# A change to a kernel

A Trainium2 kernel in Tile for eight cores. Each change is traced through the code before it is run; then its result is given, and at the end why.

## The inputs

From the reference program:

~~~python
D_MODEL = 1024
BATCH = 1
SEQ = 512
DEPTH = 2
GRID_W = 64
CTX_LEN = 256
N_MIXERS = 2
HGRN_HEAD_DIM = 128
HGRN_HEADS = D_MODEL // HGRN_HEAD_DIM
CHUNK = 64
CONV_WIDTH = 3
D_FF = 4 * D_MODEL
N_REC_LAYERS = (DEPTH + N_MIXERS - 1) // N_MIXERS
N_CONV_LAYERS = DEPTH // N_MIXERS
EPS = 1e-6
kernel_name = 'hybrid_hgrn2_shortconv_dit'
_first_inputs = setup_float32
_narrow_inputs = setup_float32
_drawn_inputs = setup_float32
def setup_float32(seed: int = 0) -> dict:
    key = jax.random.key(0)
    ks = jax.random.split(key, 19)
    nrm = jax.random.normal
    f32 = jnp.float32
    d = D_MODEL
    return {
        'x': nrm(ks[0], (BATCH, SEQ, d), f32),
        'c': nrm(ks[1], (BATCH, d), f32),
        'ctx': nrm(ks[2], (BATCH, CTX_LEN, d), f32),
        'c_ctx': nrm(ks[3], (d,), f32),
        'ada_w': nrm(ks[4], (DEPTH, d, 6 * d), f32) * (0.5 * d ** -0.5),
        'ada_b': 0.02 * nrm(ks[5], (DEPTH, 6 * d), f32),
        'norm1': 1.0 + 0.02 * nrm(ks[6], (DEPTH, d), f32),
        'norm2': 1.0 + 0.02 * nrm(ks[7], (DEPTH, d), f32),
        'norm_f': 1.0 + 0.02 * nrm(ks[8], (d,), f32),
        'mlp_w1': nrm(ks[9], (DEPTH, d, D_FF), f32) * d ** -0.5,
        'mlp_w2': nrm(ks[10], (DEPTH, D_FF, d), f32) * D_FF ** -0.5,
        'hgrn_w_in': nrm(ks[11], (N_REC_LAYERS, d, 5 * d), f32) * d ** -0.5,
        'hgrn_lb': nrm(ks[12], (2, N_REC_LAYERS, d), f32),
        'hgrn_gnorm': 1.0 + 0.02 * nrm(ks[13], (N_REC_LAYERS, d), f32),
        'hgrn_w_out': nrm(ks[14], (N_REC_LAYERS, d, d), f32) * d ** -0.5,
        'conv_w_in': nrm(ks[15], (N_CONV_LAYERS, d, 3 * d), f32) * d ** -0.5,
        'conv_w': nrm(ks[16], (N_CONV_LAYERS, CONV_WIDTH, d), f32) * CONV_WIDTH ** -0.5,
        'conv_b': 0.02 * nrm(ks[17], (N_CONV_LAYERS, d), f32),
        'conv_w_out': nrm(ks[18], (N_CONV_LAYERS, d, d), f32) * d ** -0.5,
    }
def setup_float32(seed=0):
    import zlib
    import numpy as np
    out = dict(_first_inputs(seed))
    spreads = {}
    factors = {}
    for name, (base, spread) in spreads.items():
        noise = np.random.default_rng([zlib.crc32(name.encode()), seed]).standard_normal(out[name].shape)
        drawn = base * np.exp(spread * noise) if base else spread * noise
        out[name] = __import__('jax').numpy.asarray(drawn.astype(out[name].dtype))
    for name, factor in factors.items():
        out[name] = (out[name] * factor).astype(out[name].dtype)
    return out
def setup_float32(seed=0):
    out = dict(_narrow_inputs(seed))
    wider = {'ctx': 12.0,
     'c_ctx': 12.0,
     'norm1': 5.23,
     'norm2': 4.9,
     'norm_f': 3.4,
     'hgrn_gnorm': 12.0,
     'conv_b': 11.34}
    for name, times in wider.items():
        mean = out[name].mean()
        out[name] = (mean + times * (out[name] - mean)).astype(out[name].dtype)
    return out
def setup_float32(seed=0):
    import zlib
    import numpy as np
    out = dict(_drawn_inputs(seed))
    spreads = {}
    factors = {}
    for name, (base, spread) in spreads.items():
        noise = np.random.default_rng([zlib.crc32(name.encode()), seed]).standard_normal(out[name].shape)
        drawn = base * np.exp(spread * noise) if base else spread * noise
        out[name] = __import__('jax').numpy.asarray(drawn.astype(out[name].dtype))
    for name, factor in factors.items():
        out[name] = (out[name] * factor).astype(out[name].dtype)
    return out
def setup_inputs():
    return {k: jnp.asarray(v).astype(jnp.bfloat16) for k, v in setup_float32(0).items()}
~~~

## The kernel

This version passes the check below. Parts that the changes do not touch are left out, as marked.

~~~python
import ml_dtypes
import numpy as np
from concourse import bass, mybir
ALL = ("core_a", "core_b", "hbm")
AF = mybir.ActivationFunctionType
ALU = mybir.AluOpType
BF = mybir.dt.bfloat16
F32 = mybir.dt.float32
I32 = mybir.dt.int32
GROUPS = [list(range(8))]
EPS = 1e-6
STREAMS = ((0, 128), (128, 256), (384, 128))
def constants():
    t, u = np.arange(128)[:, None], np.arange(128)[None, :]
    h = 64 * (u // 64)
    mats = [
        t == u,
        t <= u, t >= u,
        1.0 * (t <= u) - (t <= h + 31), 1.0 * (t >= u) - (t >= h + 32),
        t > u, t < u,
        np.ones((128, 128)),
    ]
    return np.concatenate([np.asarray(m, np.float32) for m in mats], axis=1).astype(ml_dtypes.bfloat16)
def input_shard_spec():
    return {}
def kernel(tc, ins, outs):
# ... lines 27 to 30 left out
    def gate(dma, on):
        tc.add_manual_dep(
            dma.ins, on.ins.name,
            mybir.DependencyInfo(mybir.DependencyClass.Sync, mybir.DependencyReason.DATA),
            reason="load order",
        )
    with tc.sbuf_pool(name="w", bufs=1) as wp, \
            tc.psum_pool(name="ps", bufs=8) as pp:
        def psum(name, dt=F32, shape=(128, 512)):
            return pp.tile(list(shape), dt, name=name, tag="ps")
        ga_cm = tc.sbuf_pool(name="gla", bufs=1)
        ap = ga_cm.__enter__()
        xt = ap.tile([128, 6, 1024], BF, name="xt")
        xsrc = ins["x"][0].rearrange("(t p) d -> p t d", p=128)
        csrc = ins["ctx"][0].rearrange("(t p) d -> p t d", p=128)
        ada0 = wp.tile([128, 8, 256], BF, name="ada0")
        cst = wp.tile([128, 8, 128], BF, name="cst")
        cc = wp.tile([128, 2, 8], BF, name="cc")
# ... lines 49 to 55 left out
        ident, ones = cst[:, 0, :], cst[:, 7, :]
        RC, RD, RM = (cst[:, 1, :], cst[:, 2, :]), (cst[:, 3, :], cst[:, 4, :]), (cst[:, 5, :], cst[:, 6, :])
        vec = wp.tile([128, 40], BF, name="vec")
        vf = wp.tile([128, 40], F32, name="vf")
# ... lines 60 to 63 left out
        epst = wp.tile([128, 1], F32, name="epst")
        nc.vector.memset(epst[:], EPS)
        zer = wp.tile([128, 64], BF, name="zer")
        nc.vector.memset(zer[:], 0.0)
        ones8 = wp.tile([128, 128], BF, name="ones8")
        nc.gpsimd.memset(ones8[:], 0.0)
        nc.gpsimd.memset(ones8[0:8, :], 1.0)
        brow = [wp.tile([128, 512], BF, name=f"brow{l}") for l in range(2)]
# ... lines 72 to 74 left out
        for s, (lo, T) in enumerate(STREAMS):
            allps.append([wp.tile([128, T], BF, name=f"n{i}p_{s}") for i in range(3)])
# ... lines 77 to 79 left out
        for s, (lo, T) in enumerate(STREAMS):
            cxs.append(wp.tile([128, T // 64, 66], BF, name=f"cx{s}"))
            nc.gpsimd.memset(cxs[s][:], 0.0)
        scs, q1z = [], []
        for d in range(2):
            sc = wp.tile([128, 4, 128], BF, name=f"scs{d}")
            nc.gpsimd.memset(sc[:], 0.0)
            scs.append(sc)
            qz = wp.tile([128, 8, 64], BF, name=f"q1z{d}")
# ... lines 89 to 92 left out
        wf = wp.tile([128, 512], BF, name="wf")
        nc.vector.memset(wf[:], 0.0)
        def fill(n, cols=512):
            pf = psum("fill")
            for _ in range(n):
                nc.tensor.matmul(pf[:, 0:cols], lhsT=wf[:, 0:128], rhs=wf[:, 0:cols], start=True, stop=True)
        win = wp.tile([128, 8, 5, 128], BF, name="win")
# ... lines 100 to 102 left out
        ss = wp.tile([128, 6], F32, name="ss")
        rst = wp.tile([128, 6], F32, name="rst")
        hT = ap.tile([128, 8, 768], BF, name="hT")
        def squares(t, act):
            junk = ap.tile([128, 1024], BF, name="junk", bufs=2)
            if act:
                nc.scalar.activation(junk[:], xt[:, t, :], AF.Square, accum_out=ss[:, t:t + 1])
            else:
                nc.vector.scalar_tensor_tensor(out=junk[:], in0=xt[:, t, :], scalar=1.0, in1=xt[:, t, :],
                                               op0=ALU.mult, op1=ALU.mult, accum_out=ss[:, t:t + 1])
        squares(1, False)
        sil_e = wp.tile([128, 16], F32, name="sil_e")
        sil_l = wp.tile([128, 16], F32, name="sil_l")
# ... lines 116 to 118 left out
        sil = wp.tile([128, 8, 2], BF, name="sil")
# ... lines 120 to 122 left out
        def project(i):
            pz = psum("pz", shape=(128, 2, 256))
            for t in range(2):
                tok = slice(256 * i + 128 * t, 256 * i + 128 * t + 128)
                for k in range(8):
                    nc.tensor.matmul(pz[:, t, :], lhsT=hT[:, k, tok], rhs=win[:, k, 0:2, :].rearrange("p j n -> p (j n)"), start=k == 0, stop=k == 7)
            return pz
        def rms(i):
            sl = slice(2 * i, 2 * i + 2)
            nc.scalar.activation(rst[:, sl], ss[:, sl], AF.Ln, scale=1.0 / 1024, bias=epst[:])
            nc.scalar.activation(rst[:, sl], rst[:, sl], AF.Exp, scale=-0.5)
            for t in range(2 * i, 2 * i + 2):
                nc.vector.tensor_scalar(out=xt[:, t, :], in0=xt[:, t, :], scalar1=rst[:, t:t + 1], scalar2=None, op0=ALU.mult)
        def turned(i):
            pts = [psum("pt", dt=BF, shape=(128, 4, 256)) for _ in range(2)]
            for dt in range(8):
                for t in range(2):
                    nc.tensor.transpose(pts[dt // 4][:, dt % 4, 128 * t:128 * t + 128], xt[:, 2 * i + t, 128 * dt:128 * dt + 128], ident)
            return pts
        def modulated(i, pts):
            for dt in range(8):
                o, src, w = hT[:, dt, 256 * i:256 * i + 256], pts[dt // 4][:, dt % 4, :], i // 2
                if dt < 4:
                    nc.scalar.activation(o, src, AF.Identity, scale=am[:, dt, w:w + 1], bias=all1t[:, dt, w:w + 1])
                else:
                    nc.vector.tensor_scalar(out=o, in0=src, scalar1=am[:, dt, w:w + 1], scalar2=all1t[:, dt, w:w + 1],
                                            op0=ALU.mult, op1=ALU.add)
# ... lines 150 to 154 left out
        own1 = wp.tile([128, 2, 2], F32, name="own1")
        own1_i = nc.vector.tensor_tensor(out=own1[:], in0=psa[:], in1=vf[:, 0:2].unsqueeze(2).broadcast_to([128, 2, 2]), op=ALU.add)
        all1 = wp.tile([128, 8, 4], F32, name="all1")
# ... lines 158 to 168 left out
        am = wp.tile([128, 8, 2], F32, name="am")
# ... lines 170 to 198 left out
        adaR = [wp.tile([128, 8, 512], BF, name="adaR0"), wp.tile([128, 8, 768], BF, name="adaR1")]
        def load_ada(l):
            n = (512, 768)[l]
            src = ins["ada_w"][l].rearrange("(p k) n -> p k n", k=8)[:, :, bass.ds(pid * n + 2048 * (1 - l), n)]
            for i in range(2 + l):
                ks = slice(4 * i, 4 * i + 4) if l == 0 else slice((0, 3, 6)[i], (3, 6, 8)[i])
                nc.sync.dma_start(out=adaR[l][:, ks, :], in_=src[:, ks, :])
        load_ada(0)
        taps = wp.tile([128, 3, 128], BF, name="taps")
        for j in range(3):
            nc.gpsimd.tensor_scalar(out=taps[:, j, :], in0=ident, scalar1=vf[:, 16 + j:17 + j], scalar2=None, op0=ALU.mult)
        xo = wp.tile([128, 4, 128], BF, name="xo")
        nc.sync.dma_start(out=xo[:], in_=xsrc[:, :, own])
        held = {}
        def load(name, shape, pairs):
            tl = wp.tile(shape, BF, name=name)
            held[name] = [nc.sync.dma_start(out=o, in_=i) for o, i in pairs(tl)]
            return tl
        wo = load("wo", [128, 8, 128], lambda tl: [(tl[:], ins["hgrn_w_out"][0].rearrange("(k p) n -> p k n", p=128)[:, :, own])])
        def load_mlp(l):
            w1 = load(f"w1_{l}", [128, 8, 512], lambda tl: [
                (tl[:, 4 * i:4 * i + 4, :], ins["mlp_w1"][l].rearrange("(k p) n -> p k n", p=128)[:, 4 * i:4 * i + 4, bass.ds(pid * 512, 512)])
                for i in range(2)])
            w2 = load(f"w2_{l}", [128, 4, 1024], lambda tl: [
                (tl[:, 2 * i:2 * i + 2, :], ins["mlp_w2"][l][bass.ds(pid * 512, 512), :].rearrange("(k p) n -> p k n", p=128)[:, 2 * i:2 * i + 2, :])
                for i in range(2)])
            return w1, w2
        mlp_w = [load_mlp(0)]
# ... lines 227 to 231 left out
        gn = ap.tile([128, 6, 2, 128], BF, name="gn")
        kk = ap.tile([128, 6, 2, 128], BF, name="kk")
        for i in range(3):
            pz = pz0 if i == 0 else project(i)
            e = ap.tile([128, 2, 256], F32, name="ze", bufs=2)
# ... lines 237 to 240 left out
            nc.vector.tensor_scalar(out=kk[:, 2 * i:2 * i + 2, :, :].rearrange("p t d n -> p t (d n)"), in0=e[:],
                                    scalar1=-1.0, scalar2=1.0, op0=ALU.mult, op1=ALU.add)
        def project_t(j, name, lo, T):
            px = psum(name + "x", shape=(128, T))
            for k in range(8):
                nc.tensor.matmul(px[:], lhsT=win[:, k, j, :], rhs=hT[:, k, lo:lo + T], start=k == 0, stop=k == 7)
            return px
        def sigmoid(px, name):
            e = ap.tile([128, 512], F32, name=name + "e")
            nc.scalar.activation(e[:], px[:], AF.Exp, scale=-1.0)
            nc.scalar.activation(e[:], e[:], AF.Ln, bias=1.0)
            sg = ap.tile([128, 512], BF, name=name + "s")
            nc.scalar.activation(sg[:], e[:], AF.Exp, scale=-1.0)
            return sg
        def times(px, sg, sl, name):
            o = ap.tile([128, sl.stop - sl.start], BF, name=name)
            nc.vector.tensor_tensor(out=o[:], in0=px[:, sl], in1=sg[:, sl], op=ALU.mult)
            return o
        qx = project_t(3, "q", 0, 512)
        qs = times(qx, sigmoid(qx, "q"), slice(0, 512), "qo")
        EARLY, LATE = (0, 64), (64, 0)
        ORDER = ([0, 1, 2, 3], [3, 2, 1, 0])
        def decays(d):
# ... lines 264 to 275 left out
            A1 = ap.tile([128, 4, 128], BF, name=f"A1{d}")
            A2 = ap.tile([128, 4, 128], BF, name=f"A2{d}")
            Aq = ap.tile([128, 4, 128], BF, name=f"Aq{d}")
            Ak = ap.tile([128, 4, 128], BF, name=f"Ak{d}")
# ... lines 280 to 283 left out
            dec = ap.tile([128, 2, 4], F32, name=f"dec{d}")
# ... lines 285 to 288 left out
            k1 = ap.tile([128, 4, 128], BF, name=f"k1{d}")
            nc.vector.tensor_tensor(out=k1[:], in0=pkt[:], in1=A2[:], op=ALU.mult)
            ko = ap.tile([128, 4, 64], BF, name=f"ko{d}")
            nc.vector.tensor_tensor(out=ko[:], in0=k1[:, :, early:early + 64], in1=dec[:, 1, :].unsqueeze(2).broadcast_to([128, 4, 64]), op=ALU.mult)
            k2 = ap.tile([128, 4, 128], BF, name=f"k2{d}")
            nc.gpsimd.tensor_tensor(out=k2[:], in0=kk[:, 0:4, d, :], in1=Ak[:], op=ALU.mult)
            q3 = qs[:].rearrange("p (t s) -> p t s", s=128)
            q1 = ap.tile([128, 4, 128], BF, name=f"q1{d}")
            nc.vector.tensor_tensor(out=q1[:], in0=q3, in1=A1[:], op=ALU.mult)
            hz = slice(32, 64) if d == 0 else slice(0, 32)
            nc.vector.tensor_copy(q1z[d][:, :, hz], q1[:].rearrange("p t (h s) -> p (t h) s", s=64)[:, :, hz])
            q2 = ap.tile([128, 4, 128], BF, name=f"q2{d}")
            nc.gpsimd.tensor_tensor(out=q2[:], in0=q3, in1=Aq[:], op=ALU.mult)
            return dec, k1, ko, k2, q1, q2
        pec = psum("pec", shape=(128, 2, 2, 128))
        for d in range(2):
            first, second = (4, 5) if d == 0 else (5, 4)
            nc.tensor.matmul(pec[:, d, first - 4, :], lhsT=RM[d], rhs=gn[:, first, d, :], start=True, stop=False)
            nc.tensor.matmul(pec[:, d, first - 4, :], lhsT=ones, rhs=gn[:, second, d, :], start=False, stop=True)
            nc.tensor.matmul(pec[:, d, second - 4, :], lhsT=RM[d], rhs=gn[:, second, d, :], start=True, stop=True)
        Ec = ap.tile([128, 2, 2, 128], BF, name="Ec")
        nc.scalar.activation(Ec[:], pec[:], AF.Exp, scale=-1.0)
        k2c = ap.tile([128, 2, 2, 128], BF, name="k2c")
        nc.vector.tensor_tensor(out=k2c[:], in0=Ec[:], in1=kk[:, 4:6, :, :].rearrange("p t d n -> p d t n"), op=ALU.mult)
        vT = ap.tile([128, 6, 128], BF, name="vT")
        def values(tiles, name):
            pv = psum(name, shape=(128, len(tiles), 128))
            for i, t in enumerate(tiles):
                for k in range(8):
                    nc.tensor.matmul(pv[:, i, :], lhsT=hT[:, k, 128 * t:128 * t + 128], rhs=win[:, k, 2, :], start=k == 0, stop=k == 7)
            nc.vector.tensor_copy(vT[:, tiles[0]:tiles[-1] + 1, :], pv[:])
# ... lines 320 to 323 left out
        own2 = wp.tile([128, 4], F32, name="own2"), wp.tile([128, 6], F32, name="own2b")
        all2 = wp.tile([128, 8, 4], F32, name="all2"), wp.tile([128, 8, 6], F32, name="all2b")
        fab = [t[:].rearrange("p r j -> p (r j)") for t in all2]
        mods = wp.tile([128, 10], F32, name="mods")
        scl = wp.tile([128, 3], F32, name="scl")
        shf = wp.tile([128, 3, 8], BF, name="shf")
        g2s = wp.tile([128, 2, 8], BF, name="g2s")
        psrs = [None, None]
        def ada_rest(l, lo=0, hi=None):
            n = (4, 6)[l]
            if lo == 0:
                psrs[l] = psum(f"psr{l}", shape=(128, n))
            psr = psrs[l]
            for i in range(lo, hi or 8 * n):
                j, k = divmod(i, 8)
                nc.tensor.matmul(psr[:, j:j + 1], lhsT=adaR[l][:, k, 128 * j:128 * j + 128], rhs=sil[:, k, 0:1], start=k == 0, stop=k == 7)
            if hi:
                return
            r = nc.vector.tensor_tensor(out=own2[l][:], in0=psr[:], in1=vf[:, 2 + 4 * l:6 + 6 * l], op=ALU.add)
            with tc.collective(replica_groups=GROUPS, shared_outs=[all2[l][:]], sems=1) as col:
                inc = col.remote_dma_broadcast_einops(all2[l][:], own2[l][:], remote_sem=col.sems[0], repeat="R p f -> S p R f")
                col.wait_inc(col.sems[0], inc, acquire=[all2[l][:]])
            return r
        def modulations(l):
            nc.vector.tensor_copy(mods[:, 4 * l:4 + 6 * l].unsqueeze(2), fab[l].rearrange("p (j r) -> p j r", r=8)[:, :, bass.ds(pid, 1)])
            for i, j, n in ((0, 2, 14),) if l == 0 else ((1, 5, 13), (2, 8, 15)):
                nc.vector.tensor_scalar(out=scl[:, i:i + 1], in0=mods[:, j:j + 1], scalar1=1.0, scalar2=vf[:, n:n + 1], op0=ALU.add, op1=ALU.mult)
            for i, lo in ((0, 8),) if l == 0 else ((1, 0), (2, 24)):
                nc.vector.tensor_copy(shf[:, i, :], fab[l][:, lo:lo + 8])
            if l == 1:
                nc.vector.tensor_copy(g2s[:, 0, :], fab[l][:, 40:48])
                nc.vector.tensor_tensor(out=g2s[:, 1, :], in0=fab[l][:, 40:48], in1=g2s[:, 0, :], op=ALU.subtract)
        def shift_bias(i, w, n, name):
            pb = psum(name, shape=(128, n))
            for j in range(n):
                for k in range(8):
                    nc.tensor.matmul(pb[:, j:j + 1], lhsT=w(k, j), rhs=shf[:, i, k:k + 1], start=k == 0, stop=k == 7)
            b = wp.tile([128, n], F32, name=name + "b")
            nc.vector.tensor_copy(b[:], pb[:])
            return b
        bias_ps = [None, None]
        def mlp_bias(l, ks=range(8)):
            if ks[0] == 0:
                bias_ps[l] = psum("pb", shape=(128, 512))
            for k in ks:
                nc.tensor.matmul(bias_ps[l][:], lhsT=shf[:, 2 * l, k:k + 1].broadcast_to([128, 128]), rhs=mlp_w[l][0][:, k, :], start=k == 0, stop=k == 7)
            if ks[-1] == 7:
                nc.scalar.activation(brow[l][0:1, :], bias_ps[l][0:1, :], AF.Copy)
        gx = project_t(4, "g", 0, 512)
        gsg = sigmoid(gx, "g")
        dve = tc.manual_schedule(engines={mybir.EngineType.DVE})
        dve.__enter__()
        Sbs, Ss, pus = [], [], []
        for d in range(2):
            pu = psum(f"pu{d}", shape=(128, 4, 128))
            for i in range(2):
                nc.tensor.matmul(pu[:, 0, :], lhsT=k2c[:, d, i, :], rhs=vT[:, 4 + i, :], start=i == 0, stop=i == 1)
            for i in range(3):
                t = ORDER[d][i]
                nc.tensor.matmul(pu[:, 1 + i, :], lhsT=dk[d][3][:, t, :], rhs=vT[:, t, :], start=True, stop=True)
            S = ap.tile([128, 4, 128], F32, name=f"S{d}")
            nc.scalar.activation(S[:, 0, :], pu[:, 0, :], AF.Copy)
            Ss.append(S)
            pus.append(pu)
        for i in range(3):
            for d in range(2):
                t = ORDER[d][i]
                nc.vector.scalar_tensor_tensor(out=Ss[d][:, i + 1, :], in0=Ss[d][:, i, :], scalar=dk[d][0][:, 0, t:t + 1],
                                               in1=pus[d][:, i + 1, :], op0=ALU.mult, op1=ALU.add)
        for d in range(2):
            Sb = ap.tile([128, 4, 128], BF, name=f"Sb{d}")
            nc.gpsimd.tensor_copy(Sb[:], Ss[d][:])
            Sbs.append(Sb)
        for d in range(2):
# ... lines 398 to 400 left out
            for t in range(4):
                for half in range(2):
                    for b in range(2):
                        r = 64 * half + 32 * b
                        cs = slice(64 * half, 64 * half + 64)
                        rhs = q1[:, t, cs] if b == d else q1z[d][:, 2 * t + half, :]
                        nc.tensor.matmul(psc[r:r + 32, t, cs], lhsT=k1[:, t, r:r + 32], rhs=rhs, start=True, stop=True, tile_position=(0, r))
                es, ls = slice(early, early + 64), slice(late, late + 64)
                nc.tensor.matmul(psc[es, t, ls], lhsT=ko[:, t, :], rhs=q1[:, t, ls], start=True, stop=True, tile_position=(0, early))
                nc.tensor.matmul(psc[ls, t, es], lhsT=k1[:, t, ls], rhs=zer[:], start=True, stop=True, tile_position=(0, late))
            nc.vector.copy_predicated(out=scs[d][:], mask=RC[d].bitcast(mybir.dt.uint16).unsqueeze(1).broadcast_to([128, 4, 128]), data=psc[:])
        act = tc.manual_schedule(engines={mybir.EngineType.Activation})
        act.__enter__()
        SL = [slice(lo, lo + T) for lo, T in STREAMS]
        gs = [times(gx, gsg, SL[0], "go0"), None, None]
        ada_rest(0, 0, 8)
        pos = [psum(f"po{s}", shape=(128, T)) for s, (lo, T) in enumerate(STREAMS)]
        chunk = [(s, slice(u, u + 128)) for s, (lo, T) in enumerate(STREAMS) for u in range(0, T, 128)]
        for d in range(2):
            if d == 1:
                ada_rest(0, 8, 20)
            for t, (s, cols) in enumerate(chunk):
                nc.tensor.matmul(pos[s][:, cols], lhsT=vT[:, t, :], rhs=scs[d][:, t, :], start=d == 0 and cols.start == 0, stop=False, skip_group_check=True)
        ob = wp.tile([128, 512], BF, name="ob")
        ogs = [wp.tile([128, T], F32, name=f"og{s}") for s, (lo, T) in enumerate(STREAMS)]
        orss = [wp.tile([128, T], F32, name=f"ors{s}") for s, (lo, T) in enumerate(STREAMS)]
        pms = [None] * 3
        def readout_sum(s):
            T = STREAMS[s][1]
            osq = ap.tile([128, T], BF, name=f"osq{s}")
            nc.scalar.activation(osq[:], pos[s][:], AF.Square)
            pms[s] = psum("pm", shape=(128, T))
            nc.tensor.matmul(pms[s][:], lhsT=ones, rhs=osq[:], start=True, stop=True)
        def readout_gate(s):
            nc.vector.scalar_tensor_tensor(out=ogs[s][:], in0=pos[s][:], scalar=vf[:, 20:21], in1=gs[s][:], op0=ALU.mult, op1=ALU.mult)
        def readout_rms(s):
            nc.scalar.activation(orss[s][:], pms[s][:], AF.Ln, scale=1.0 / 128, bias=epst[:])
            nc.scalar.activation(orss[s][:], orss[s][:], AF.Exp, scale=-0.5)
        def readout_end(s):
            nc.vector.tensor_tensor(out=ob[:, SL[s]], in0=ogs[s][:], in1=orss[s][:], op=ALU.mult)
        def states(ts):
            for t in ts:
                s, cols = chunk[t]
                for d in range(2):
                    nc.tensor.matmul(pos[s][:, cols], lhsT=Sbs[d][:, ORDER[d].index(t), :], rhs=dk[d][5][:, t, :], start=False, stop=d == 1, skip_group_check=True)
        xT = wp.tile([128, 512], F32, name="xT")
        states([0, 1, 2])
        readout_sum(0)
        readout_gate(0)
        states([3])
        gs[1] = times(gx, gsg, SL[1], "go1")
        ada_rest(0, 20)
        readout_sum(1)
        readout_rms(0)
        readout_end(0)
        readout_gate(1)
        readout_rms(1)
        readout_end(1)
        modulations(0)
        pxo = psum("pxo", dt=BF, shape=(128, 512))
        for t in range(4):
            nc.tensor.transpose(pxo[:, 128 * t:128 * t + 128], xo[:, t, :], ident)
        gs[2] = times(gx, gsg, SL[2], "go2")
        readout_sum(2)
        nc.scalar.activation(xT[:], pxo[:], AF.Copy)
        readout_gate(2)
        readout_rms(2)
        act.__exit__(None, None, None)
        ada_rest(1)
        mlp_bias(0, range(0, 3))
        ga_cm.__exit__(None, None, None)
        st_cm = tc.sbuf_pool(name="streams", bufs=1, reuse_waits="tile")
        ap = st_cm.__enter__()
        class Stream:
            def __init__(self, s, lo, T):
                self.s, self.lo, self.T, self.TT, self.G, self.cx = s, lo, T, T // 128, 256 // T, cxs[s]
            def tile(self, shape, dt, name, tag=None):
                return (wp if tag == "full1" else ap).tile(shape, dt, name=f"{name}_{self.s}", tag=f"{tag or name}_{self.s}")
        def exchange(st, pairs, form):
            with tc.collective(replica_groups=GROUPS, shared_outs=[d for d, _, _ in pairs], sems=len(pairs), stream=f"s{st.s}") as col:
                incs = [col.remote_dma_broadcast_einops(d, src, remote_sem=col.sems[i], **{form: pat}) for i, (d, src, pat) in enumerate(pairs)]
                for i, (d, _, _) in enumerate(pairs):
                    col.wait_inc(col.sems[i], incs[i], acquire=[d])
        def gather(st, name, src, tag):
            full = st.tile([128, 8, st.T], BF, name, tag)
            exchange(st, [(full[:], src, "R p f -> S p R f")], "repeat")
            return full
        def linear(ps, w, src):
            n = len(src)
            for k in range(n):
                nc.tensor.matmul(ps, lhsT=w(k), rhs=src[k], start=k == 0, stop=k == n - 1)
        def as_row(cols, row):
            n = len(cols)
            pw = psum("row", shape=(128, n, 128))
            for j in range(n):
                for i, col in enumerate(cols[j]):
                    nc.tensor.matmul(pw[:, j, :], lhsT=col.broadcast_to([128, 128]), rhs=ident, start=i == 0 and j == 0,
                                     stop=i == len(cols[j]) - 1, skip_group_check=True)
            nc.scalar.activation(row.rearrange("p (j n) -> p j n", n=128), pw[:], AF.Copy)
        g2row = wp.tile([128, 1024], F32, name="g2row")
        nfrow = wp.tile([128, 128], F32, name="nfrow")
        def gate_row(h):
            as_row([[g2s[:, i, j:j + 1] for i in range(2)] for j in range(4 * h, 4 * h + 4)], g2row[:, 512 * h:512 * h + 512])
        def gate_weights(ks, after):
            for k in ks:
                w = mlp_w[1][1][:, k, 0:512]
                gate(nc.vector.tensor_tensor(out=w, in0=w, in1=g2row[:, 0:512], op=ALU.mult), after)
        def mean_sq(st):
            pr = psum("pr", shape=(128, st.T))
            nc.tensor.matmul(pr[:], lhsT=ones8[:], rhs=st.allp[:], start=True, stop=True)
            L = ap.tile([128, st.T], F32, name=f"lnms{st.T}", bufs=2)
            nc.scalar.activation(L[:], pr[:], AF.Ln, scale=1.0 / 1024, bias=epst[:])
            return L
        def norm_scale(st, i):
            st.hb = st.tile([128, st.T], BF, "hb")
            nc.vector.tensor_scalar(out=st.hb[:], in0=st.x[:], scalar1=scl[:, i:i + 1], scalar2=None, op0=ALU.mult)
            st.sq = st.tile([128, st.T], BF, "sq")
            nc.scalar.activation(st.sq[:], st.x[:], AF.Square)
        def norm_gather(st, i):
            T = st.T
            pss = psum("pss", shape=(128, T))
            nc.tensor.matmul(pss[:], lhsT=ones, rhs=st.sq[:], start=True, stop=True)
            part = st.tile([1, T], BF, "sspart")
            r = st.sspart = nc.scalar.activation(part[:], pss[0:1, :], AF.Copy)
            if i == 1 and st.s == 0:
                gate(held["w2_1"][0], r)
            st.full = st.tile([128, 8, T], BF, f"n{i}", f"full{i % 2}")
            st.allp = allps[st.s][i]
            exchange(st, [(st.full[:], st.hb[:], "R p f -> S p R f"),
                          (st.allp[0:8, :], part[:], "R p f -> S (R p) f")], "repeat")
        def mlp_up(st, l, mid=None):
            T, G, w1 = st.T, st.G, mlp_w[l][0]
            st.hid = st.tile([128, 4, T], BF, "hid")
            st.srow = st.tile([128, T], BF, "srow")
            def rms_row():
                L = mean_sq(st)
                r = st.srow_i = nc.scalar.activation(st.srow[:], L[:], AF.Exp, scale=0.5)
                if l == 0 and st.s == 0:
                    gate(held["cin"][0], r)
                if l == 0 and st.s == 1:
                    gate(held["cwo"][0], r)
                if l == 0:
                    st.g2r = st.tile([128, T], F32, "g2r")
                    nc.scalar.activation(st.g2r[:], L[:], AF.Exp, scale=-1.0)
                    nc.vector.tensor_scalar(out=st.g2r[:], in0=st.g2r[:], scalar1=mods[:, 3:4], scalar2=None, op0=ALU.mult)
            def finish(ph, f0):
                for g in range(G):
                    nc.tensor.matmul(ph[:, g, :], lhsT=brow[l][:, 128 * (f0 + g):128 * (f0 + g) + 128], rhs=st.srow[:],
                                     start=False, stop=True, skip_group_check=True)
                u = ap.tile([128, G, T], BF, name=f"u{T}", bufs=3)
                nc.scalar.activation(u[:], ph[:], AF.Relu)
                nc.vector.tensor_tensor(out=st.hid[:, f0:f0 + G, :], in0=u[:], in1=u[:], op=ALU.mult)
            last = None
            for f0 in range(0, 4, G):
                ph = psum("ph", shape=(128, G, T))
                for g in range(G):
                    f = f0 + g
                    for k in range(8):
                        nc.tensor.matmul(ph[:, g, :], lhsT=w1[:, k, 128 * f:128 * f + 128], rhs=st.full[:, k, :],
                                         start=k == 0 and g == 0, stop=False, skip_group_check=True)
                if last is None:
                    rms_row()
                    if mid:
                        mid()
                else:
                    finish(*last)
                last = (ph, f0)
            finish(*last)
        def mlp_down(st, lo=0, hi=8):
            T, G, w2, hid = st.T, st.G, mlp_w[0][1], st.hid
            if lo == 0:
                st.part = st.tile([128, 8, T], BF, "part")
            step = 4 if lo == 0 and hi >= 4 else G
            d0 = lo
            while d0 < hi:
                n = max(min(step, hi - d0), G)
                pys = [psum("py", shape=(128, G, T)) for _ in range(n // G)]
                for ks in ((0, 1, 2), (3,)):
                    for i in range(n):
                        dt = d0 + i
                        for k in ks:
                            nc.tensor.matmul(pys[i // G][:, i % G, :], lhsT=w2[:, k, 128 * dt:128 * dt + 128], rhs=hid[:, k, :],
                                             start=k == 0 and i % G == 0, stop=k == 3, skip_group_check=True)
                for i, py in enumerate(pys):
                    o = st.part[:, d0 + i * G:d0 + i * G + G, :]
                    if i % 2 == (d0 // G % 2 if n == G else 0):
                        nc.scalar.activation(o, py[:], AF.Copy)
                    else:
                        nc.vector.tensor_copy(o, py[:])
                d0 += n
            if hi == 8:
                st.recv = st.tile([128, 8, st.T], BF, "recv")
                exchange(st, [(st.recv[:], st.part[:], "R p S f -> S p R f")], "rearrange")
        def mlp_last(st, ts, between=None):
            w2, hid = mlp_w[1][1], st.hid
            if ts[0] == 0:
                st.part = st.tile([128, st.TT, 8, 128], BF, "part")
                st.recv = st.tile([128, st.TT, 8, 128], BF, "recv")
                pc = psum("pcol", shape=(128, st.TT))
                for t in range(st.TT):
                    nc.tensor.matmul(pc[:, t:t + 1], lhsT=st.allp[:, 128 * t:128 * t + 128], rhs=ones8[:, 0:1], start=True, stop=True)
                st.r2 = st.tile([128, st.TT], F32, "r2")
                nc.scalar.activation(st.r2[:], pc[:], AF.Ln, scale=1.0 / 1024, bias=epst[:])
                nc.scalar.activation(st.r2[:], st.r2[:], AF.Exp, scale=-1.0)
            for t in ts:
                pys = [psum("pyl", shape=(128, 4, 128)) for _ in range(2)]
                for ks in ((0, 1, 2), (3,)):
                    if between and ks[0] == 3:
                        between()
                    for h in range(2):
                        for k in ks:
                            nc.tensor.matmul(pys[h][:].rearrange("p r n -> p (r n)"), lhsT=hid[:, k, 128 * t:128 * t + 128],
                                             rhs=w2[:, k, 512 * h:512 * h + 512], start=k == 0, stop=k == 3)
                part = st.part[:, t, :, :]
                nc.scalar.activation(part[:, 0:4, :], pys[0][:], AF.Copy, scale=st.r2[:, t:t + 1])
                nc.vector.scalar_tensor_tensor(out=part[:, 4:8, :], in0=pys[1][:], scalar=st.r2[:, t:t + 1],
                                               in1=g2row[:, 512:1024].rearrange("p (r n) -> p r n", n=128), op0=ALU.mult, op1=ALU.mult)
                exchange(st, [(st.recv[:, t, :, :], part, "R p S f -> S p R f")], "rearrange")
        def residual(st, ps, g, name):
            n = st.tile([128, st.T], F32, name)
            nc.vector.scalar_tensor_tensor(out=n[:], in0=ps, scalar=g, in1=st.x[:], op0=ALU.mult, op1=ALU.add)
            st.x = n
        def wout(st):
            py = psum("pyo", shape=(128, st.T))
            linear(py[:], lambda k: wo[:, k, :], [st.of[:, k, :] for k in range(8)])
            st.x = xT[:, st.lo:st.lo + st.T]
            residual(st, py[:], mods[:, 0:1], "x1")
            norm_scale(st, 0)
        def reduced(st):
            px = psum("px", shape=(128, st.T))
            linear(px[:], lambda k: ident, [st.recv[:, k, :] for k in range(8)])
            n = st.tile([128, st.T], F32, "x2")
            nc.vector.tensor_tensor(out=n[:], in0=px[:], in1=st.g2r[:], op=ALU.mult)
            nc.vector.tensor_tensor(out=n[:], in0=n[:], in1=st.x[:], op=ALU.add)
            st.x = n
            norm_scale(st, 1)
        def conv(st, before_last=None, before_taps=None):
            conv_in(st, before_last)
            if before_taps:
                before_taps()
            conv_taps(st)
        def conv_in(st, before_last=None):
            T = st.T
            r = ap.tile([128, T], F32, name=f"r{T}", bufs=2)
            us = [None] * 3
            for j in (2, 1, 0):
                if j == 0 and before_last:
                    before_last()
                pj = psum("pj", shape=(128, T))
                linear(pj[:], lambda k: cin[:, k, j, :], [st.full[:, k, :] for k in range(8)])
                if j == 2:
                    L = mean_sq(st)
                    nc.scalar.activation(r[:], L[:], AF.Exp, scale=-0.5)
                us[j] = ap.tile([128, T], F32, name=f"cu{j}{T}")
                nc.vector.tensor_tensor(out=us[j][:], in0=pj[:], in1=r[:], op=ALU.mult)
            for j in (2, 0):
                nc.scalar.activation(us[j][:], us[j][:], AF.Identity, bias=bcv[:, j:j + 1])
            R = T // 64
            v3 = lambda t: t.rearrange("p (r w) -> p r w", w=64)
            cx = st.cx
            nc.vector.scalar_tensor_tensor(out=cx[:, :, 1:65], in0=v3(us[1][:]), scalar=bcv[:, 1:2], in1=v3(us[2][:]), op0=ALU.add, op1=ALU.mult)
            st.u0 = us[0]
        def conv_taps(st):
            T, cx = st.T, st.cx
            R = T // 64
            v3 = lambda t: t.rearrange("p (r w) -> p r w", w=64)
            py = psum("pcv", shape=(128, R, 64))
            for j in range(3):
                nc.tensor.matmul(py[:], lhsT=taps[:, j, :], rhs=cx[:, :, j:j + 64], start=j == 0, stop=j == 2)
            z = st.tile([128, T], BF, "cz")
            nc.vector.scalar_tensor_tensor(out=v3(z[:]), in0=py[:], scalar=vf[:, 19:20], in1=v3(st.u0[:]), op0=ALU.add, op1=ALU.mult)
            st.zf = gather(st, "zf", z[:], "full2")
        def conv_out(st):
            py = psum("pyo", shape=(128, st.T))
            linear(py[:], lambda k: cwo[:, k, :], [st.zf[:, k, :] for k in range(8)])
            residual(st, py[:], mods[:, 6:7], "x3")
            norm_scale(st, 2)
            st.x3 = st.tile([128, 2, st.T], BF, "x3b")
            nc.scalar.activation(st.x3[:, 0, :], st.x[:], AF.Copy)
            nc.vector.tensor_tensor(out=st.x3[:, 1, :], in0=st.x[:], in1=st.x3[:, 0, :], op=ALU.subtract)
        def turn(st):
            st.px, st.yfull = [], st.tile([128, st.TT, 8, 65], F32, "yfull")
            for t in range(st.TT):
                st.px.append(psum("pxl", shape=(128, 128)))
                for i in range(2):
                    nc.tensor.matmul(st.px[t][:], lhsT=st.x3[:, i, 128 * t:128 * t + 128], rhs=ident, start=i == 0, stop=False, skip_group_check=True)
        def fin(st, t=0):
            px = st.px[t]
            for k in range(8):
                nc.tensor.matmul(px[:], lhsT=ident, rhs=st.recv[:, t, k, :], start=False, stop=k == 7, skip_group_check=True)
            y = st.tile([128, 65], F32, f"y{t}")
            junk = ap.tile([128, 128], F32, name="junk4", bufs=2)
            nc.scalar.activation(junk[:], px[:], AF.Square, scale=1.0 / 32, accum_out=y[:, 64:65])
            nc.vector.tensor_tensor(out=y[:, 0:64].bitcast(BF), in0=px[:], in1=nfrow[:], op=ALU.mult)
            exchange(st, [(st.yfull[:, t, :, :], y[:], "R p f -> S p R f")], "repeat")
        def store(st, t=0):
            rs = st.tile([128, 1], F32, f"rs{t}")
            nc.vector.tensor_reduce(out=rs[:], in_=st.yfull[:, t, :, 64:65].rearrange("p r o -> p (r o)"), axis=mybir.AxisListType.X, op=ALU.add)
            nc.scalar.activation(rs[:], rs[:], AF.Ln, scale=1.0, bias=epst[:])
            nc.scalar.activation(rs[:], rs[:], AF.Exp, scale=-0.5)
            res = st.tile([128, 8, 128], BF, f"res{t}")
            src = st.yfull[:, t, :, 0:64].bitcast(BF)
            nc.scalar.activation(res[:, 0:3, :], src[:, 0:3, :], AF.Copy, scale=rs[:])
            nc.vector.tensor_scalar(out=res[:, 3:8, :], in0=src[:, 3:8, :], scalar1=rs[:], scalar2=None, op0=ALU.mult)
            nc.sync.dma_start(out=out[0, st.lo + 128 * t:st.lo + 128 * t + 128, :], in_=res[:].rearrange("p r f -> p (r f)"))
        a, b, c = (Stream(i, *v) for i, v in enumerate(STREAMS))
        def gather_of(st):
            with tc.high_priority():
                st.of = gather(st, "of", ob[:, st.lo:st.lo + st.T], "full1")
        def rows_b():
            norm_gather(b, 0)
            wout(c)
        gather_of(a)
        gather_of(b)
        wout(a)
        readout_end(2)
        modulations(1)
        dve.__exit__(None, None, None)
        mlp_bias(0, range(3, 6))
        norm_gather(a, 0)
        gather_of(c)
        wout(b)
        mlp_bias(0, range(6, 8))
        mlp_up(a, 0, rows_b)
        norm_gather(c, 0)
        gate_row(0)
        mlp_down(a)
        mlp_up(b, 0)
        reduced(a)
        mlp_down(b, 0, 4)
        bcv = shift_bias(1, lambda k, j: cin[:, k, j, :], 3, "bcv")
        norm_gather(a, 1)
        mlp_down(b, 4, 6)
        gate_row(1)
        as_row([[vec[:, 21:22]]], nfrow[:])
        conv(a, None, lambda: mlp_down(b, 6, 8))
        mlp_up(c, 0)
        mlp_bias(1, range(0, 2))
        reduced(b)
        conv_out(a)
        mlp_down(c, 0, 4)
        norm_gather(b, 1)
        mlp_bias(1, range(2, 4))
        norm_gather(a, 2)
        mlp_down(c, 4, 8)
        gate_weights([0, 1], a.sspart)
        mlp_bias(1, range(4, 6))
        conv(b, None, lambda: mlp_bias(1, range(6, 8)))
        mlp_up(a, 1)
        gate_weights([2, 3], a.srow_i)
        reduced(c)
        turn(a)
        conv_out(b)
        norm_gather(c, 1)
        mlp_last(a, [0], lambda: norm_gather(b, 2))
        conv_in(c)
        def between():
            conv_taps(c)
            fin(a)
        mlp_up(b, 1, between)
        conv_out(c)
        mlp_last(b, [0], lambda: norm_gather(c, 2))
        mlp_last(b, [1])
        turn(b)
        mlp_up(c, 1, lambda: fin(b, 0))
        turn(c)
        tail = tc.manual_schedule(engines={mybir.EngineType.DVE, mybir.EngineType.Activation, mybir.EngineType.Pool})
        tail.__enter__()
        fin(b, 1)
        mlp_last(c, [0])
        store(a)
        store(b, 0)
        store(b, 1)
        fin(c)
        store(c)
        tail.__exit__(None, None, None)
        order_cm.__exit__(None, None, None)
        st_cm.__exit__(None, None, None)
~~~

## The check

Each version is built for the chip and then run in the instruction-level simulator with its race detector on. The run must end, and the outputs must be finite and agree with the reference within bounds. A version can fail by a data race, a semaphore race, a deadlock, NaN or inf, wrong values, a read of memory that it has not written, or a refusal by the build. The simulator fills memory that was never written with NaN and refuses most reads of bytes that still belong to an earlier tile. Tile gives a tile its slot at its first write; tiles of one tag take their slots in the order in which the code first writes them, while other ready work may be reordered; a deadlock over slots is found when the kernel is built. The race detector takes semaphore waits and drains, with what follows from them, as order. Queue order serves between TensorE's matmuls and transposes, except in the row-tile case below; on another engine it does not order a compute instruction's write after an earlier compute instruction's read, whatever the distance. It also counts as data races, when nothing orders them, two engines on one PSUM bank and 32-partition quadrant, reads included; two matmuls from different row tiles of one tiling mode into one bank and quadrant; and two Pool instructions in which different Q7 cores both read or both write the same 16 partitions, the cores being counted from each operand's start partition. A wait on an engine's compute instruction covers its earlier compute instructions. Most reads of SBUF or PSUM bytes last written under another tensor's name are refused, padding included.

## Change 1, to the kernel above

~~~diff
--- before.py
+++ after.py
@@ -361,14 +361,22 @@
             b = wp.tile([128, n], F32, name=name + "b")
             nc.vector.tensor_copy(b[:], pb[:])
             return b
-        bias_ps = [None, None]
-        def mlp_bias(l, ks=range(8)):
-            if ks[0] == 0:
-                bias_ps[l] = psum("pb", shape=(128, 512))
-            for k in ks:
-                nc.tensor.matmul(bias_ps[l][:], lhsT=shf[:, 2 * l, k:k + 1].broadcast_to([128, 128]), rhs=mlp_w[l][0][:, k, :], start=k == 0, stop=k == 7)
-            if ks[-1] == 7:
-                nc.scalar.activation(brow[l][0:1, :], bias_ps[l][0:1, :], AF.Copy)
+        bias_ps, bcol = [None, None], [None, None]
+        def bias_cols(l, fs):
+            if fs[0] == 0:
+                bias_ps[l] = psum("pb", shape=(128, 4))
+            for f in fs:
+                for k in range(8):
+                    nc.tensor.matmul(bias_ps[l][:, f:f + 1], lhsT=mlp_w[l][0][:, k, 128 * f:128 * f + 128], rhs=shf[:, 2 * l, k:k + 1],
+                                     start=k == 0, stop=k == 7)
+            if fs[-1] == 3:
+                bcol[l] = wp.tile([128, 4], BF, name=f"bcol{l}")
+                nc.vector.tensor_copy(bcol[l][:], bias_ps[l][:])
+        def bias_row(l):
+            pw = psum("pbr", shape=(128, 4, 128))
+            for f in range(4):
+                nc.tensor.matmul(pw[:, f, :], lhsT=bcol[l][:, f:f + 1].broadcast_to([128, 128]), rhs=ident, start=True, stop=True)
+            nc.scalar.activation(brow[l][0:1, :].rearrange("p (f n) -> p f n", n=128), pw[0:1, :, :], AF.Copy)
         gx = project_t(4, "g", 0, 512)
         gsg = sigmoid(gx, "g")
         dve = tc.manual_schedule(engines={mybir.EngineType.DVE})
@@ -461,13 +469,12 @@
         for t in range(4):
             nc.tensor.transpose(pxo[:, 128 * t:128 * t + 128], xo[:, t, :], ident)
         gs[2] = times(gx, gsg, SL[2], "go2")
+        ada_rest(1)
         readout_sum(2)
         nc.scalar.activation(xT[:], pxo[:], AF.Copy)
         readout_gate(2)
         readout_rms(2)
         act.__exit__(None, None, None)
-        ada_rest(1)
-        mlp_bias(0, range(0, 3))
         ga_cm.__exit__(None, None, None)
         st_cm = tc.sbuf_pool(name="streams", bufs=1, reuse_waits="tile")
         ap = st_cm.__enter__()
@@ -603,18 +610,25 @@
                 nc.scalar.activation(st.r2[:], pc[:], AF.Ln, scale=1.0 / 1024, bias=epst[:])
                 nc.scalar.activation(st.r2[:], st.r2[:], AF.Exp, scale=-1.0)
             for t in ts:
-                pys = [psum("pyl", shape=(128, 4, 128)) for _ in range(2)]
+                nb = 4 if st.TT == 1 and st.s == 2 else 2
+                w = 8 // nb
+                pys = [psum("pyl", shape=(128, w, 128)) for _ in range(nb)]
+                order = (2, 0, 3, 1) if nb == 4 else (0, 1)
                 for ks in ((0, 1, 2), (3,)):
                     if between and ks[0] == 3:
                         between()
-                    for h in range(2):
+                    for h in order:
                         for k in ks:
                             nc.tensor.matmul(pys[h][:].rearrange("p r n -> p (r n)"), lhsT=hid[:, k, 128 * t:128 * t + 128],
-                                             rhs=w2[:, k, 512 * h:512 * h + 512], start=k == 0, stop=k == 3)
+                                             rhs=w2[:, k, 128 * w * h:128 * w * h + 128 * w], start=k == 0, stop=k == 3)
                 part = st.part[:, t, :, :]
-                nc.scalar.activation(part[:, 0:4, :], pys[0][:], AF.Copy, scale=st.r2[:, t:t + 1])
-                nc.vector.scalar_tensor_tensor(out=part[:, 4:8, :], in0=pys[1][:], scalar=st.r2[:, t:t + 1],
-                                               in1=g2row[:, 512:1024].rearrange("p (r n) -> p r n", n=128), op0=ALU.mult, op1=ALU.mult)
+                for h in order:
+                    o = part[:, w * h:w * h + w, :]
+                    if h < nb // 2:
+                        nc.scalar.activation(o, pys[h][:], AF.Copy, scale=st.r2[:, t:t + 1])
+                    else:
+                        nc.vector.scalar_tensor_tensor(out=o, in0=pys[h][:], scalar=st.r2[:, t:t + 1],
+                                                       in1=g2row[:, 128 * w * h:128 * w * h + 128 * w].rearrange("p (r n) -> p r n", n=128), op0=ALU.mult, op1=ALU.mult)
                 exchange(st, [(st.recv[:, t, :, :], part, "R p S f -> S p R f")], "rearrange")
         def residual(st, ps, g, name):
             n = st.tile([128, st.T], F32, name)
@@ -703,6 +717,16 @@
             nc.scalar.activation(res[:, 0:3, :], src[:, 0:3, :], AF.Copy, scale=rs[:])
             nc.vector.tensor_scalar(out=res[:, 3:8, :], in0=src[:, 3:8, :], scalar1=rs[:], scalar2=None, op0=ALU.mult)
             nc.sync.dma_start(out=out[0, st.lo + 128 * t:st.lo + 128 * t + 128, :], in_=res[:].rearrange("p r f -> p (r f)"))
+        def store_last(st):
+            rs = st.tile([128, 1], F32, "rsl")
+            src = st.yfull[:, 0, :, 0:64].bitcast(BF)
+            nc.vector.tensor_reduce(out=rs[:], in_=st.yfull[:, 0, :, 64:65].rearrange("p r o -> p (r o)"), axis=mybir.AxisListType.X, op=ALU.add)
+            nc.gpsimd.tensor_scalar(out=rs[:], in0=rs[:], scalar1=EPS, scalar2=-0.5, op0=ALU.add, op1=ALU.pow)
+            for h, n in ((0, 1), (4, 2)):
+                res = st.tile([128, 4, 128], BF, f"resl{h}")
+                nc.scalar.activation(res[:, 0:n, :], src[:, h:h + n, :], AF.Copy, scale=rs[:])
+                nc.vector.tensor_scalar(out=res[:, n:4, :], in0=src[:, h + n:h + 4, :], scalar1=rs[:], scalar2=None, op0=ALU.mult)
+                nc.sync.dma_start(out=out[0, st.lo:st.lo + 128, 128 * h:128 * h + 512], in_=res[:].rearrange("p r f -> p (r f)"))
         a, b, c = (Stream(i, *v) for i, v in enumerate(STREAMS))
         def gather_of(st):
             with tc.high_priority():
@@ -714,13 +738,14 @@
         gather_of(b)
         wout(a)
         readout_end(2)
+        bias_cols(0, range(4))
+        fill(1)
         modulations(1)
         dve.__exit__(None, None, None)
-        mlp_bias(0, range(3, 6))
         norm_gather(a, 0)
         gather_of(c)
         wout(b)
-        mlp_bias(0, range(6, 8))
+        bias_row(0)
         mlp_up(a, 0, rows_b)
         norm_gather(c, 0)
         gate_row(0)
@@ -735,17 +760,16 @@
         as_row([[vec[:, 21:22]]], nfrow[:])
         conv(a, None, lambda: mlp_down(b, 6, 8))
         mlp_up(c, 0)
-        mlp_bias(1, range(0, 2))
+        bias_cols(1, [0, 1])
         reduced(b)
         conv_out(a)
         mlp_down(c, 0, 4)
         norm_gather(b, 1)
-        mlp_bias(1, range(2, 4))
+        bias_cols(1, [2, 3])
         norm_gather(a, 2)
         mlp_down(c, 4, 8)
         gate_weights([0, 1], a.sspart)
-        mlp_bias(1, range(4, 6))
-        conv(b, None, lambda: mlp_bias(1, range(6, 8)))
+        conv(b, None, lambda: bias_row(1))
         mlp_up(a, 1)
         gate_weights([2, 3], a.srow_i)
         reduced(c)
@@ -759,20 +783,19 @@
             fin(a)
         mlp_up(b, 1, between)
         conv_out(c)
+        tail = tc.manual_schedule(engines={mybir.EngineType.DVE, mybir.EngineType.Activation, mybir.EngineType.Pool})
+        tail.__enter__()
         mlp_last(b, [0], lambda: norm_gather(c, 2))
+        store(a)
         mlp_last(b, [1])
         turn(b)
         mlp_up(c, 1, lambda: fin(b, 0))
         turn(c)
-        tail = tc.manual_schedule(engines={mybir.EngineType.DVE, mybir.EngineType.Activation, mybir.EngineType.Pool})
-        tail.__enter__()
         fin(b, 1)
-        mlp_last(c, [0])
-        store(a)
-        store(b, 0)
+        mlp_last(c, [0], lambda: store(b, 0))
         store(b, 1)
         fin(c)
-        store(c)
+        store_last(c)
         tail.__exit__(None, None, None)
         order_cm.__exit__(None, None, None)
         st_cm.__exit__(None, None, None)
~~~

### Trace

1. The hunks in order.
 - `mlp_bias` becomes `bias_cols` (PSUM `pb` [128,4], new `wp` tiles `bcol0/1` [128,4] bf16) plus `bias_row` (PSUM `pbr` [128,4,128], writes row 0 of `brow[l]`).
 - `ada_rest(1)` moves ahead of `readout_sum(2)`, into the region with DVE and ACT in code order; the first `mlp_bias(0, ...)` call goes.
 - `mlp_last` uses four `pyl` banks of 256 columns for stream c, in order (2, 0, 3, 1).
 - `store_last` is new: tiles `rsl`, `resl0`, `resl4`, one Pool `tensor_scalar` with `pow`, two output DMAs.
 - Calls change: `bias_cols(0, range(4))`, `fill(1)`, `bias_row(0)`, `bias_cols(1, ...)` twice, `bias_row(1)` before b's taps.
 - `tail` opens earlier, `store(a)` and `store(b, 0)` move up, and `store_last(c)` replaces `store(c)`.

2. Algebra of the bias. `bias_cols` leaves out[m, f] = sum over p, k of w1[p, k, 128f+m] * shf[p, 2l, k]. In `bias_row`, lhsT is column f broadcast to 128 columns and rhs is `ident`, so every row of `pw[:, f, :]` holds bcol[n, f] at n. `pw[0:1, :, :]` written through "p (f n) -> p f n" puts hidden unit 128f+n at column 128f+n, where `finish` reads `brow[l][:, 128 * (f0 + g):...]`. The old row was rounded to bf16 once; now `bcol` rounds once and the identity product is exact. The values agree.

3. PSUM bits in `pb`. For f=0, k=0 has start and k=1..7 add; f=1 starts only after f=0 is complete, and so on to f=3. The Trainium skill's PSUM page says a starting matmul clears the bits of the whole bank, not the data, so finished columns keep their sums and none is added to later. For l=1 the bank stays open from `[0, 1]` to `[2, 3]`, with nothing half accumulated between them. The same holds for the four single-matmul groups of `pbr`. No engine reads either bank before its last matmul.

4. Who writes the inputs? `shf[:, 0, :]` comes from `modulations(0)`, traced in the readout region before `bias_cols(0, ...)`. `shf[:, 2, :]` comes from `modulations(1)`, traced before `mlp_up(c, 0)` and so before `bias_cols(1, [0, 1])`. `bcol[l]` is written when `fs[-1] == 3`: f=3 in the full call and in `[2, 3]`, both before the matching `bias_row`. `bias_row(0)` precedes `mlp_up(a, 0)`, and `bias_row(1)` runs in `conv(b)`, before `mlp_up(a, 1)`. The other rows of `brow` are set in lines left out, which the change does not touch.

5. Does the moved `ada_rest(1)` close a cycle? DVE order is now `gs[2]`, own2 add, `readout_gate(2)`. The add needs `psr1`, whose matmuls need `adaR[1]` and `sil`; neither comes from `readout_sum(2)` as far as the printed lines show (the call that loads `adaR[1]` is left out). Slots by first write: gx, psr0, pos0, pos1, pos2, pm0, pm1, pxo make eight, psr1 is ninth. psr0 is freed by the first own2 add, gx by `gs[2]`, pos0 by `readout_gate(0)`, all ahead of the new add on DVE, and none waits on psr1. pm2 follows with further banks free. No cycle.

6. DVE around `bias_cols(0)`: residual of a, `readout_end(2)`, the bcol copy, `modulations(1)`. The copy waits for PE matmuls placed after `wout(a)`, whose operands do not depend on `modulations(1)`. `fill(1)` writes a bank that nobody reads, from the memset `wf`; the bank is released after its matmul.

7. `mlp_last` indices. For a and b, nb=2, w=4: h=0 covers columns 0:512 on ACT, h=1 covers 512:1024 on DVE with `g2row[:, 512:1024]`, as before. For c, nb=4, w=2: h=2 takes w2 columns 512:768, part 4:6, `g2row` 512:768; h=3 takes 768:1024, part 6:8; h=0 and h=1 take 0:256 and 256:512, part 0:2 and 2:4, on ACT. `gate_weights` scaled exactly columns 0:512, so `h < nb // 2` splits at the right place. Each `pyl` pads to a bank of its own, so ACT and DVE reads never share one.

8. Slots at the end: when c's tiles are first written, the live banks are b's second `pxl` (freed by `fin(b, 1)`), c's `pxl`, `pcol` and four `pyl`, at most seven of eight. Listing the tiles 0..3 while writing 2, 0, 3, 1 does no harm, since slots go by first write.

9. The longer `tail` region: is there a wait on something later on the same engine? ACT: r2 of b, `sspart` of c, pyl copy, `store(a)`, pyl copy of b[1], L and srow of c, square of `fin(b, 0)`, relus, square of `fin(b, 1)`, r2 of c, `store(b, 0)`, pyl copies of c. `store(a)` needs `fin(a)`, traced in `mlp_up(b, 1)` before the region. `store(b, 0)` needs the exchange of `fin(b, 0)`, three calls earlier. Every core sends these before its own wait, so peers do not wait in a ring. `mlp_last(c)` calls `between` once, after the k=0..2 matmuls; the store adds no PE work or bank. Exchanges within each stream keep their order.

10. `store_last`. The sum over eight cores of y[:, 64] is the mean of squares, because `fin` scales by 1/32 before squaring; (sum + EPS)^-0.5 equals the earlier Ln/Exp pair. h=0, n=1: ACT copies group 0, DVE groups 1..3; h=4, n=2: ACT 4..5, DVE 6..7 into res 2:4. The DMAs cover columns 0:512 and 512:1024, so each output element is written once and each `resl` element before its DMA.

11. Is the Pool instruction legal? `rs` is SBUF fp32, starts at partition 0 and is written by the DVE reduce; GPSIMD is barred from PSUM, which it does not touch. Tile orders DVE to Pool to ACT and DVE. The Trainium skill does not say whether Pool has `pow`; the kernel already runs `nc.gpsimd.tensor_scalar` with two-operand forms, and nothing printed refuses the op. This remains the one open uncertainty.

12. Space: `bcol0/1` add 8 bytes each before padding; `resl0` and `resl4` take 1024 bytes each in place of one 2048-byte `res0_2`. Growth is negligible.

13. Weighing. No ordering, index, bit or slot fault followed from the steps. The riskiest new access is the in-place `op1=ALU.pow` on `rs` between the DVE reduce and its readers, closed by Tile's tracking on the same tile. The forecast is a pass, with slight doubt left for that op and for the longer in-order region.

Verdict before the run: it passes the check (chance of passing: 87 in 100).

### Result

The version was refused by the build.

~~~text
AssertionError: tensor_scalar on nc.gpsimd: op0=add and op1=pow must each be one of bypass, add, subtract, mult, max, min, is_equal, is_gt, is_ge, is_le, is_lt, the Pool engine's TENSOR_SCALAR op set (neuron-cc: NCC_IXCG966 "Instruction engine check failed (Pool)"; a bit-vector op pair is a Vector-engine-only form there, NCC_IBIR766). not_equal and the bit-vector ops run on nc.vector.tensor_scalar; divide, pow, mod and abs_max on neither engine's tensor_scalar
~~~

## Trying a fix

The message refuses a `tensor_scalar` on `nc.gpsimd` with op0=add and op1=pow: Pool's set holds add but not pow, and the last clause denies pow to the Vector form too. The printed line is the one that change 1 added in `store_last`, `nc.gpsimd.tensor_scalar(out=rs[:], in0=rs[:], scalar1=EPS, scalar2=-0.5, op0=ALU.add, op1=ALU.pow)`. Step 11 left the op open, and its precedent, the `taps` line, uses only mult. A repair has to supply (sum + EPS)^-0.5 in `rs` between the reduce and the scaled copies. Moving the line to `nc.vector` would be refused as well, so the ScalarE pair of `store` fits: Ln with bias `epst`, then Exp with scale -0.5. No other printed `tensor_scalar` uses pow. The split tiles and the two output DMAs stay.

~~~diff
--- before.py
+++ after.py
@@ -722,5 +722,6 @@
             src = st.yfull[:, 0, :, 0:64].bitcast(BF)
             nc.vector.tensor_reduce(out=rs[:], in_=st.yfull[:, 0, :, 64:65].rearrange("p r o -> p (r o)"), axis=mybir.AxisListType.X, op=ALU.add)
-            nc.gpsimd.tensor_scalar(out=rs[:], in0=rs[:], scalar1=EPS, scalar2=-0.5, op0=ALU.add, op1=ALU.pow)
+            nc.scalar.activation(rs[:], rs[:], AF.Ln, scale=1.0, bias=epst[:])
+            nc.scalar.activation(rs[:], rs[:], AF.Exp, scale=-0.5)
             for h, n in ((0, 1), (4, 2)):
                 res = st.tile([128, 4, 128], BF, f"resl{h}")
~~~

The refused op is gone, and both replacements already run in `store`, on a tile of the same shape and dtype. They sit on ScalarE after the reduce and before both readers, so no wait points backwards and no tile is added. The refusal came while the code was traced, so a slot deadlock from the longer in-order region, or a slip in the bias columns or the four-bank `pyl` form, could still show. The steps on these hold as far as the printed lines go, so a pass is likely. Chance of passing: 86 in 100.

The patched version passed the check.

The run confirms that the build accepts `store_last` with the ScalarE pair and that the rest of change 1 passes the check with it; the patched version was not run on a chip. The patch cures the fault and adds no wait beyond the data dependence. It gives up one part of the change, the use of Pool for this step: both operations now stand in the in-order ScalarE code. No other printed line needs mending.

## Why change 1 failed

The deciding rule comes from the message: each operator of a Pool `tensor_scalar` must be in that engine's set, wherever the operands lie. The assertion fires when the call `store_last(c)` reaches the line. Before the change, `store(c)` formed the same power through `AF.Ln` with `bias=epst[:]` and `AF.Exp`, so no operator set was in question there.

On a chip. The build refuses this version, so no program exists and nothing reaches a chip.

The trace in hindsight. Step 11 went wrong. It asked whether Pool has `pow` and answered with "the kernel already runs `nc.gpsimd.tensor_scalar` with two-operand forms, and nothing printed refuses the op". The only printed Pool `tensor_scalar` in the passing kernel is the taps line, with `scalar2=None, op0=ALU.mult`: one operator, and an ordinary one. As far as the printed lines show, the precedent was false, and the absence of a refusal was no test. The step did call the op an open uncertainty, yet the forecast stayed a pass.

The printed code gave a warning. The inverse square roots in `rms`, `readout_rms`, `conv_in` and `store` all go through `AF.Ln` and `AF.Exp`, and `ALU.pow` appears nowhere in the printed parts of the passing kernel. Step 13 then named this very instruction the riskiest but closed it by Tile's tracking, which answers ordering and not legality.

Step 8's list, b's second `pxl`, c's `pxl`, `pcol` and four `pyl`, does add up to seven, and the patched version, with the same tiles, passed the build. Step 10's algebra was right.

To carry over. When a change moves arithmetic to a Pool `tensor_scalar`, check each of `op0` and `op1` by name against that engine's operator set; `pow` is outside it, and by the message outside the Vector engine's `tensor_scalar` too.
